# A change to a kernel

A Trainium2 kernel in raw Bass. Each change is traced through the code before it is run; then its result is given, and at the end why.

## The inputs

From the reference program:

~~~python
D_MODEL = 2048
BATCH = 1
SEQ = 256
DEPTH = 1
N_Q_HEADS = 32
N_KV_HEADS = 4
GROUP = N_Q_HEADS // N_KV_HEADS
HEAD_DIM = 64
ATTN_WIDTH = N_Q_HEADS * HEAD_DIM
KV_WIDTH = N_KV_HEADS * HEAD_DIM
WINDOW = 128
BLOCK = 128
NEG_INF = -1e30
N_BUCKETS = 32
MAX_DISTANCE = 128
LRU_WIDTH = D_MODEL
LRU_BLOCKS = 16
LRU_BLOCK_W = LRU_WIDTH // LRU_BLOCKS
CONV_WIDTH = 4
LRU_C = 8.0
D_FF = 4 * D_MODEL
EPS = 1e-6
IN_SPLITS = (LRU_WIDTH, LRU_WIDTH, ATTN_WIDTH, KV_WIDTH, KV_WIDTH, D_MODEL, D_MODEL)
IN_WIDTH = sum(IN_SPLITS)
DEPTH_2 = 2
HEAD_DIM_2 = 128
H_FOX = 6
H_DSA = 6
H_MEM = 4
D_FOX = H_FOX * HEAD_DIM_2
D_DSA = H_DSA * HEAD_DIM_2
D_MEMG = H_MEM * HEAD_DIM_2
D_MIX = D_FOX + D_DSA + D_MEMG
IDX_HEADS = 16
IDX_DIM = 64
INDEX_TOPK = 256
N_MEM = 256
Q_BLOCK = 128
ROPE_THETA = 10000.0
LN_EPS = 1e-5
ALPHA = (2 * DEPTH_2) ** 0.25
BETA = (8 * DEPTH_2) ** -0.25
NEG = -1e30
N_IN = sum(SPLITS)
_drawn_inputs = setup_inputs
def setup_inputs(seed=0):
    out = dict(first_inputs(seed))
    for name, value in second_inputs(seed + 1).items():
        if name != "x":
            out[name + "_2"] = value
    return out
def setup_inputs(seed=0):
    import zlib
    import numpy as np
    out = dict(_drawn_inputs(seed))
    spreads = {}
    factors = {'norm1_g': 8.0,
     'conv_b': 5.41,
     'lru_wa': 2.68,
     'lru_ba': 8.0,
     'lru_bx': 8.0,
     'attn_sinks': 8.0,
     'rel_bias': 3.42,
     'norm2_g': 5.761,
     'final_g': 2.689,
     'mem_2': 3.666,
     'b_forget_2': 40.752,
     'w_mem_kv_2': 3.523}
    for name, (base, spread) in spreads.items():
        noise = np.random.default_rng([zlib.crc32(name.encode()), seed]).standard_normal(out[name].shape)
        drawn = base * np.exp(spread * noise) if base else spread * noise
        out[name] = __import__('jax').numpy.asarray(drawn.astype(out[name].dtype))
    for name, factor in factors.items():
        out[name] = (out[name] * factor).astype(out[name].dtype)
    return out
~~~

## The kernel

This version passes the check below. Parts that the changes do not touch are left out, as marked.

~~~python
from collections import deque
from contextlib import ExitStack
import numpy as np
import concourse.bass as bass
from concourse import mybir
F32 = mybir.dt.float32
F32R = mybir.dt.float32r
ALU = mybir.AluOpType
ACT = mybir.ActivationFunctionType
AX = mybir.AxisListType
D = 2048
S = 256
NB = D // 128
EPS = 1e-6
LN_EPS = 1e-5
ALPHA = 4 ** 0.25
NEG = -1e30
TAKEN = -3e38
SC1 = 64 ** -0.5
SC2 = 128 ** -0.5
V_N1, V_CW, V_CB, V_BA, V_BX, V_LAM, V_N2, V_FG = 0, 16, 80, 96, 112, 128, 144, 160
V_LNG, V_LNB, V_C, V_ADA, V_SINK, V_BF = 176, 208, 240, 256, 352, 384
V_END = 396
C_ONE, C_ID, C_P64, C_P128, C_U = 0, 128, 256, 384, 512
C_COS128, C_SIN128, C_COS64, C_SIN64, C_END = 768, 1024, 1280, 1536, 1792
CH = 1024
NRAW = 5
NSP = 4
AHEAD = NSP - 1
def build(nc, d_x, d_mem, d_vec, d_cst, d_hot, d_relb, d_ada, d_lru, d_w, d_s2, d_out):
    ctx = ExitStack()
    with ctx:
        cur = [16512]
        def place(nbytes):
            at = cur[0]
            cur[0] += nbytes
            return at
        def at(name, shape, off, dt=F32):
# ... lines 39 to 43 left out
        whi = at("whi", [128, NSP, CH], o_hi, F32R)
        wlo = at("wlo", [128, NSP, CH], o_lo, F32R)
        RES = at("RES", [128, NB, S], place(NB * S * 4))
# ... lines 47 to 54 left out
        cst = at("cst", [128, C_END], place(C_END * 4))
# ... lines 56 to 65 left out
        LP = at("LP", [128, 3, 2, S], o_lp)
        PT = at("PT", [128, 2, 4, 128], o_pt)
        BT = at("BT", [128, 2, 2, S], o_bt)
        TG = at("TG", [128, 4, 512], o_tg)
        SM = at("SM", [128, 4, 6, 2], o_sm)
# ... lines 71 to 73 left out
        U = cst[:, C_U:C_U + 256]
# ... lines 75 to 78 left out
        MM = at("MM", [128, NB, S], o_a + 49152)
# ... lines 80 to 102 left out
        TK = at("TK", [128, 2, 22], o_acc + 2560)
        LF = at("LF", [128, 2, 6], o_acc + 2752)
# ... lines 105 to 113 left out
        pS2 = nc.alloc_psum_tensor("pS2", [128, 2, 512], F32)
        pS = pS2[:, 0, :]
        pT, pO, pM = (nc.alloc_psum_tensor(f"p{i}", [128, 512], F32) for i in "TOM")
# ... lines 117 to 122 left out
        def dma_sem(name):
            return ctx.enter_context(nc.semaphore(name))
# ... lines 125 to 127 left out
        def wait(e, toks):
            for sem, v in toks:
                if reached.get((e, id(sem)), 0) < v:
                    reached[(e, id(sem))] = v
                    prog[e].append(lambda eng, sem=sem, v=v: eng.wait_ge(sem, v))
        def op(e, fn, *toks):
            wait(e, toks)
            sem = sems[e]
            tok = signal(sem, 1)
            prog[e].append(lambda eng: fn(eng).then_inc(sem, 1))
            if e == "pe":
                st["pe"] = tok
            return tok
        def quiet(e, fn, *toks):
            wait(e, toks)
            prog[e].append(fn)
        def dma(e, out, in_, sem, *toks):
            wait(e, toks)
            tok = signal(sem, 16)
            prog[e].append(lambda eng: eng.dma_start(out, in_).then_inc(sem, 16))
            return tok
        def tt(e, out, a, b, o, *toks):
            return op(e, lambda g: g.tensor_tensor(out, a, b, o), *toks)
        def ts(e, out, a, s1, o1, s2, o2, *toks):
            if o2 is None:
                return op(e, lambda g: g.tensor_scalar(out, a, s1, None, o1), *toks)
            return op(e, lambda g: g.tensor_scalar(out, a, s1, s2, o1, o2), *toks)
        def stt(out, a, s, b, o0, o1, *toks):
            return op("dve", lambda g: g.scalar_tensor_tensor(out=out, in0=a, scalar=s, in1=b, op0=o0, op1=o1), *toks)
        def act(out, in_, f, *toks, **kw):
            return op("act", lambda g: g.activation(out, in_, f, **kw), *toks)
        def over(ap, n):
            a = list(ap.ap)
            return bass.AP(tensor=ap.tensor, offset=ap.offset, ap=[list(a[0]), [0, n]] + [list(z) for z in a[1:]])
# ... lines 162 to 174 left out
        st = {"dma": 0, "split": 0, "w": 0, "main": 0, "tick": 0, "pe": None, "span": 2}
# ... lines 176 to 190 left out
        def push_split():
# ... lines 192 to 203 left out
            elif kind == "ada":
                g, kt = el["g"], el["kt"]
                k = g % 2 if g < 4 else 0
                ac = acc[k]
                cs = CS[:, kt:kt + 1]
                if kt == 0:
                    t = ts("dve", ac[:, :], raw[r][:, :], cs, ALU.mult, None, None, landed[i], t_cs, *acc_free[k])
                else:
                    t = stt(ac[:, :], raw[r][:, :], cs, ac[:, :], ALU.mult, ALU.add, landed[i], ada_last[0])
                ada_last[0] = t
                release(i, [t])
                if kt == NB - 1:
                    def fold(g=g, t=t, k=k, ac=ac):
                        for j in range(8):
                            o, w = pM[:, j:j + 1], ac[:, j * 128:(j + 1) * 128]
                            f = lambda e, o=o, w=w: e.matmul(o, w, ones[:, 0:1], start=True, stop=True)
                            if j < 7:
                                quiet("pe", f, t, t_cst, *free["M"])
                            else:
                                tp = op("pe", f, t)
                        tm = tt("dve", mod[:, 8 * g:8 * g + 8], pM[:, 0:8], vec[:, V_ADA + 8 * g:V_ADA + 8 * g + 8],
                                ALU.add, tp, t_vec)
                        free["M"] = [tm]
# ... lines 227 to 230 left out
                    else:
                        defer(2, fold)
            elif kind == "mem":
# ... lines 234 to 236 left out
                wt = el["after"]()
                th = act(mh[:, 4 * q:4 * q + 4, :], src, ACT.Copy, landed[i], *wt)
                tl = tt("dve", ml[:, 4 * q:4 * q + 4, :], src, v32(mh[:, 4 * q:4 * q + 4, :]), ALU.subtract, landed[i], th, *wt)
                release(i, [th, tl])
                el["done"][q] = [th, tl]
            st["split"] += 1
        def ensure(i):
            while st["split"] <= i and st["split"] < len(stream):
                push_split()
# ... lines 246 to 260 stand in the diff
        def tick():
            st["tick"] += 1
            due = [x for x in later if x[0] <= st["tick"]]
# ... lines 264 to 269 stand in the diff
            while later:
# ... lines 271 to 277 stand in the diff
        free = {k: [] for k in ("S", "T", "O", "M", "TG0", "TG1", "TG2", "TG3", "BT0", "BT1", "PT0", "PT1",
                                "LP0", "LP1", "LP2", "SM0", "SM1", "SM2", "SM3")}
        main_free = [[] for _ in range(3)]
        steps = []
        def unit(src, u, nkc, xact, evac, mode="f", kt0=0, width=256, kc0=0):
            steps.append(("unit", dict(src=src, u=u, nkc=nkc, x=xact, evac=evac, mode=mode, kt0=kt0, width=width, kc0=kc0)))
        def call(fn):
            steps.append(("call", fn))
        def run_unit(s):
# ... lines 287 to 292 left out
            width = s["width"]
            last = None
            for c in range(s["nkc"]):
# ... lines 296 to 299 left out
                slot = el["slot"]
                mms = []
                for k in range(4):
                    kt = s["kt0"] + 4 * c + k
                    for t in x["toks"][kt]:
                        mms.append(("w", t))
                    w0 = k * width
                    def feat(col, o, kt=kt, w0=w0):
                        h, l = whi[:, slot, w0 + col:w0 + col + 128], wlo[:, slot, w0 + col:w0 + col + 128]
                        xh, xl = x["hi"][:, kt, :], x["lo"][:, kt, :]
                        mms.extend([("m", o, h, xh), ("m", o, h, xl), ("m", o, l, xh)])
                    def toks(col, n, stride, off, kt=kt, w0=w0):
                        h, l = whi[:, slot, w0 + col:w0 + col + n], wlo[:, slot, w0 + col:w0 + col + n]
                        for t in range(2):
                            o = ps[:, off + t * stride:off + t * stride + n]
                            xh = x["hi"][:, kt, t * 128:(t + 1) * 128]
                            xl = x["lo"][:, kt, t * 128:(t + 1) * 128]
                            mms.extend([("m", o, xh, h), ("m", o, xh, l), ("m", o, xl, h)])
                    if s["mode"] == "f":
                        feat(0, ps[:, 0:256])
                        feat(128, ps[:, 256:512])
# ... lines 321 to 328 stand in the diff
                        wait("pe", [m[1]])
                        continue
                    fn = lambda e, m=m, f=first, z=(c == s["nkc"] - 1 and j == endm): e.matmul(
                        m[1], m[2], m[3], start=f, stop=z, skip_group_check=True)
                    first = False
                    if j == endm:
                        last = op("pe", fn)
                    else:
                        quiet("pe", fn)
                sp_free[slot] = [last]
                if c < s["nkc"] - 1:
                    tick()
            main_free[b] = s["evac"](ps, last)
            tick()
# ... lines 343 to 346 left out
        t_vec = dma("pool", vec[:, :], d_vec, s_in)
        t_cst = dma("pool", cst[:, :], d_cst, s_in2)
        dma("pool", hot[:, :], d_hot, s_hot)
        t_hot = dma("pool", relb[:, :], d_relb, s_hot)
        s_x = dma_sem("s_x")
        t_x = dma("pool", RES[:, :, :], d_x, s_x)
# ... lines 353 to 355 left out
        t0 = act(LPS[:, 0, :], v(V_C, 16), ACT.Tanh, t_vec, scale=0.5)
        t0 = stt(LPS[:, 1, :], LPS[:, 0, :], 1.0, v(V_C, 16), ALU.add, ALU.mult, t0)
        t_cs = ts("dve", CS[:, :], LPS[:, 1, :], 0.5, ALU.mult, None, None, t0)
        def log1p_exp(tmp, z_abs, n, tz):
            e, d, s, q, p = (tmp(i) for i in range(5))
            t = act(e, z_abs, ACT.Exp, tz, scale=-1.0)
            t = ts("dve", d, e, 2.0, ALU.add, None, None, t)
            t = op("dve", lambda g: g.reciprocal(d, d), t)
            t = tt("dve", s, e, d, ALU.mult, t)
            t = tt("dve", q, s, s, ALU.mult, t)
            t = ts("dve", p, q, 1.0 / 17, ALU.mult, None, None, t)
            for k in (15, 13, 11, 9, 7, 5, 3):
                t = stt(p, p, 1.0 / k, q, ALU.add, ALU.mult, t)
# ... lines 369 to 383 left out
        def stat_sq(j, src, tok):
            k = j % 2
            tq = act(TG[:, k, :], src, ACT.Square, tok, *free[f"TG{k}"])
# ... lines 387 to 390 left out
        def stat_mm(j, src, tq):
            wt = free["S"] if j == 0 else []
            quiet("pe", lambda e: e.matmul(pS[:, 0:256], ones, src[:, 0:256], start=(j == 0), stop=False,
                                           skip_group_check=True), tq, t_cst, *wt)
            st["stat"] = op("pe", lambda e: e.matmul(pS[:, 0:256], ones, src[:, 256:512], start=False, stop=(j == 7),
                                                     skip_group_check=True), tq)
# ... lines 397 to 399 left out
        def total(bk, key, acc_, src, t_src, mark):
            for n, (x, t) in enumerate(((acc_, st[key]), (src, t_src))):
                for h in range(2):
                    tp = op("pe", lambda e, x=x, h=h, n=n: e.matmul(
                        bk[:, 0:256], ones, x[:, h * 256:(h + 1) * 256], start=(n == 0 and h == 0), stop=(n == 1 and h == 1),
                        skip_group_check=True), t, t_cst, *free["S" if bk is pS else "T"])
            st[mark] = tp
        def square_up(j, tok):
# ... lines 408 to 412 left out
            tq = act(TG[:, k, :], src, ACT.Square, tok, *free[f"TG{k}"])
# ... lines 414 to 444 left out
        def emit_h(b, kind, tr, g, sh, last_read, tmod=()):
            wh = [last_read] if last_read else []
            hi, lo, r = Hhi[:, b, :], Hlo[:, b, :], RES[:, b, :]
# ... lines 448 to 455 left out
            sl, key = tslot(b)
# ... lines 457 to 477 left out
        def x_first():
            for j in range(8):
                stat_sq(j, pair(RES, j), t_x)()
            tr = rstd(EPS)
            for j in range(8):
                xrtok.append(tt("dve", XR[:, 2 * j:2 * j + 2, :], RES[:, 2 * j:2 * j + 2, :], over(Rv, 2), ALU.mult, tr, t_x))
        def norm1():
            tm = stt(A1v[:, :], mod[:, 16:32], 1.0, v(V_N1, 16), ALU.add, ALU.mult, modtok[2], modtok[3], t_vec)
            for b in range(NB):
                restok[b] = [t_x]
                sl, key = tslot(b)
                w = tfree.get(key, free["TG2"] + free["TG3"])
                g, sh, hi, lo = A1v[:, b:b + 1], mod[:, b:b + 1], Hhi[:, b, :], Hlo[:, b, :]
# ... lines 491 to 514 left out
        def X():
# ... lines 516 to 543 left out
        def lru_gates(j):
            def f():
                w = LW[j // 2][:, :].rearrange("p (b g m) -> p b g m", b=4, g=2)
                tps = []
                for g, bk, key in ((0, pS, "S"), (1, pT, "T")):
                    for h in range(2):
                        b = 2 * j + h
                        fn = lambda e, g=g, h=h, b=b, bk=bk: e.matmul(
                            bk[:, h * 256:(h + 1) * 256], w[:, b % 4, g, :], XC[:, b, :], start=(h == 0), stop=True,
                            skip_group_check=True)
# ... lines 554 to 589 left out
        def lru_scan():
            for q in range(4):
                sl = MM[:, 4 * q:4 * q + 4, :]
                t = act(sl, sl, ACT.Sqrt, *mmtok[4 * q + 3])
                t2_ = op("dve", lambda e, q=q: e.memset(MM[:, 4 * q:4 * q + 4, 0:1], 0.5), t)
                t3 = tt("dve", XC[:, 4 * q:4 * q + 4, :], XC[:, 4 * q:4 * q + 4, :], sl, ALU.mult, t2_, t,
# ... lines 596 to 600 left out
        for j in range(8):
            unit(w_in, 8 + j, 4, X, evac_q(j))
            if j < 7:
                call(lambda j=j: defer(1, lru_gates(j)))
            if j == 6:
                call(lambda: defer(2, lru_gates(7)))
        unit(w_in, 16, 4, X, evac_copy(KT, ktok, 0))
        call(lambda: defer(1, lru_scan))
        vtok = [[]]
        def evac_tok(dst, c0, tokl, n=256):
            def f(ps, tp):
                t = act(dst[:, :, c0:c0 + n], ps[:, :].rearrange("p (t c) -> p t c", t=2), ACT.Copy, tp)
# ... lines 613 to 615 left out
        unit(w_in, 17, 4, X, evac_tok(VT, 0, vtok), mode="t")
        s_bt = [dma_sem("s_bt0"), dma_sem("s_bt1")]
        jn = [0]
        def attn_steps(heads, nk, scale, bias, out, sink=None, pre=None, outtok=None, d64=False):
            n = jn[0]
            jn[0] += 1
            nkt = nk // 128
            L = LP[:, n % 3, :, 0:nk]
            lp, pt, sm = f"LP{n % 3}", f"PT{n % 2}", f"SM{n % 4}"
            mx, nm, rs, es, rd = (SM[:, n % 4, i, :] for i in range(5))
            Tv = pT[:, 0:2 * nkt * 128].rearrange("p (a q) -> p a q", q=128)
            Pv = PT[:, n % 2, 0:2 * nkt, :]
            s = {}
            def s0():
                bi, bt = (None, []) if bias is None else bias()
                for i, (q, k, _, tk) in enumerate(heads()):
# ... lines 632 to 659 stand in the diff
                    t = tt("dve", rs, rs, es, ALU.add, t)
                t = op("dve", lambda e: e.reciprocal(rd, rs), t)
                for i in range(2):
                    t2_ = act(L[:, i, :], L[:, i, :], ACT.Copy, t, scale=rd[:, i:i + 1])
                free[sm] = [t2_]
                s["p"] = t2_
            def s2():
                for i in range(2):
                    for k in range(nkt):
                        a = i * nkt + k
# ... lines 670 to 678 stand in the diff
                    o = pO[i * 64:(i + 1) * 64, 0:128] if d64 else pO[:, i * 128:(i + 1) * 128]
                    for k in range(nkt):
                        fn = lambda e, i=i, k=k, o=o, w=hs[i][2][k]: e.matmul(
                            o, w, Pv[:, i * nkt + k, :], start=(k == 0), stop=(k == nkt - 1), skip_group_check=True)
                        tp = op("pe", fn, s["pt"], *hs[i][3], *free["O"])
                free[pt] = [tp]
                src = mirrored(pO[:, 0:128]) if d64 else pO[:, 0:256].rearrange("p (a q) -> p a q", a=2)
                t = act(out, src, ACT.Copy, tp, *(s.get("war", [])))
                free["O"] = [t]
                outtok(t)
# ... lines 689 to 692 left out
        def load_bt(b):
            def f():
                k = b % 2
                for i, h in enumerate(PERM[b]):
                    src = bass.AP(tensor=gdram.tensor, offset=h * 384, ap=[[1, 128], [1, 256]])
                    t = dma("pool", BT[:, k, i, :], src, s_bt[k], t_g, *free[f"BT{k}"])
                bt_at[b] = t
            return f
        def att_jobs():
            st["span"] = 3
            load_bt(0)()
            load_bt(1)()
            for b in range(NB):
                grp = b // 8
                for t in (0, 1):
                    nk = 128 * (t + 1)
                    def heads(b=b, t=t, nk=nk, grp=grp):
                        out = []
                        for i in range(2):
                            r = slice(64 * i, 64 * i + 64)
                            g = 2 * grp + i
                            out.append((AT[r, b, t * 128:(t + 1) * 128], KT[r, grp, 0:nk],
# ... lines 715 to 717 left out
                    def bias(b=b, t=t, nk=nk):
                        return BT[:, b % 2, :, 256 - nk:256], [bt_at[b]]
                    def pre(tok, b=b, t=t):
                        if t == 1:
                            free[f"BT{b % 2}"] = [tok]
                            if b + 2 < NB:
                                load_bt(b + 2)()
                    def done(tok, b=b):
                        ytok[b] = ytok[b] + [tok]
                    js, _ = attn_steps(heads, nk, SC1, bias, AT[:, b, t * 128:(t + 1) * 128],
                                       sink=v(V_SINK + 2 * b, 2), pre=pre, outtok=done, d64=True)
# ... lines 729 to 738 left out
        def evac_gate(j):
            def f(ps, tp):
                g0, g1, g2 = TG[:, 0, :], TG[:, 1, :], TG[:, 2, :]
# ... lines 742 to 796 left out
        def evac_yb(j):
            def f(ps, tp):
                g0, g1 = TG[:, 0, :], TG[:, 1, :]
# ... lines 800 to 851 left out
        def norm2():
            last = st["pe"]
            def head():
                tr = rstd(EPS)
# ... lines 856 to 872 left out
        def evac_ff1(f_, j):
            def f(ps, tp):
                k = f_ % 2
                a, b_ = TG[:, 2 * (j % 2), :], TG[:, 2 * (j % 2) + 1, :]
                ka, kb = f"TG{2 * (j % 2)}", f"TG{2 * (j % 2) + 1}"
# ... lines 878 to 885 left out
        def ff1(f_):
            if f_ < 2:
                call(lambda: fread.__setitem__(f_, [st["ffw"]]))
            for j in range(4):
                unit(w_f1, 4 * f_ + j, 4, X, evac_ff1(f_, j))
        def ff2(f_):
            k = f_ % 2
            for j in range(8):
                unit(w_f2, j, 2, lambda k=k: {"hi": Fh[k], "lo": Fl[k], "toks": ftok[k]},
# ... lines 895 to 902 left out
        def norm3():
            last = st["pe"]
            def head():
                tr = rstd(EPS)
                for q in range(4):
                    def blocks(q=q):
                        for b in range(q * 4, q * 4 + 4):
                            emit_h(b, "rms", tr, v(V_FG + b), None, last)
                    defer(1 + q, blocks)
            defer(1, head)
        call(norm3)
        kv_unit(0, 2, mem0, memtok0)
        kv_unit(0, 3, mem0, memtok0)
# ... lines 916 to 921 stand in the diff
            s_ = {}
            a_war = lambda: [st["a_end"]]
            call(lambda: st.__setitem__("a_end", st["pe"]))
            def evac_rope(dst, j, cc, name):
# ... lines 926 to 948 stand in the diff
                    tk[name][2 * j] = tk[name][2 * j + 1] = [t]
                    return [t]
                return f
            def evac_v(dst, j, name):
                def f(ps, tp):
                    t = act(dst[:, :, j * 256:(j + 1) * 256], ps[:, :].rearrange("p (t c) -> p t c", t=2), ACT.Copy,
                            tp, *a_war())
                    tk1[name][0] = tk1[name][0] + [t]
# ... lines 957 to 975 stand in the diff
                    bf = v(V_BF + 6 * l, 6)
                    ta = tt("dve", z, TK[:, :, 16:22], over(bf, 2), ALU.add, tw, t_vec)
                    tb = ts("dve", LF[:, :, :], z, 0.0, ALU.min, None, None, ta)
                    ta = stt(c6(0), c6(0), -1.0, c6(0), ALU.mult, ALU.max, tb)
                    p_, ta = log1p_exp(lambda i: c6(1 + i), c6(0), 12, ta)
                    lf = LF[:, :, :].rearrange("p t h -> p (t h)")
                    ta = stt(lf, p_, -2.0, lf, ALU.mult, ALU.add, ta)
                    s_["lf"] = ta
                    defer(2, sums)
                def sums():
                    ta = s_["lf"]
                    quiet("pe", lambda e: e.matmul(pM[:, 0:6], U[:, 0:128], LF[:, 0, :], start=True, stop=True,
                                                   skip_group_check=True), ta, *free["M"])
                    quiet("pe", lambda e: e.matmul(pM[:, 6:12], ones, LF[:, 0, :], start=True, stop=False,
                                                   skip_group_check=True))
                    tq = op("pe", lambda e: e.matmul(pM[:, 6:12], U[:, 0:128], LF[:, 1, :], start=False, stop=True,
                                                     skip_group_check=True))
# ... lines 993 to 1000 stand in the diff
                nk = 128 * (t + 1)
                n = jn[0]
                jn[0] += 1
                L = LP[:, n % 3, :, 0:nk]
                lp = f"LP{n % 3}"
                x_ = {}
                def s0():
                    for i in range(2):
                        r = slice(64 * i, 64 * i + 64)
                        tp = op("pe", lambda e, i=i, r=r: e.matmul(
                            pS2[:, i, 0:nk], IQ[r, b, t * 128:(t + 1) * 128], IK[r, 0:nk], start=True,
                            stop=True, skip_group_check=True), *tk["IQ"][b], s_["ik"], *free["S"])
                    sv = pS2[:, :, 0:nk]
                    ta = act(L, sv, ACT.Relu, tp, *free[lp], scale=0.125)
                    free["S"] = [ta]
                    x_["a"] = ta
                def s1():
                    ta = x_["a"]
                    for i in range(2):
                        w = TK[:, t, 2 * b + i:2 * b + i + 1]
                        if b == 0 and i == 0:
                            ta = ts("dve", sc_t[t], L[:, 0, :], w, ALU.mult, None, None, ta, s_["w"],
                                    *st.get("sc_read", []))
                        else:
                            ta = stt(sc_t[t], L[:, i, :], w, sc_t[t], ALU.mult, ALU.add, ta, x_["a"], *sctok[t])
                        sctok[t] = [ta]
                    free[lp] = [ta]
                return [s0, s1]
            def causal(ap, t, nk, reps, tok):
                pat = [[-1, nk]] if reps == 1 else [[0, reps], [-1, nk]]
                return op("pool", lambda e: e.affine_select(out=ap, in_=ap, pattern=pat, compare_op=ALU.is_ge, fill=NEG,
                                                            base=128 * t, channel_multiplier=1), *tok)
            def top_steps(t):
                nk = 128 * (t + 1)
                a = sc_t[t]
                def start():
                    sctok[t] = [causal(a, t, nk, 1, sctok[t])]
# ... lines 1038 to 1044 left out
            def big_attn(Q, K, V_, n, y0, pairs, qn, kn, vn, bias_of, nk_of, scale=SC2):
                for pr in range(pairs):
                    for t in (0, 1):
                        nk = nk_of(t)
# ... lines 1049 to 1059 left out
                        pre, bi, fb = bias_of(pr, t, nk)
                        js, sd = attn_steps(heads, nk, scale, bi, Y[:, y0 + 2 * pr:y0 + 2 * pr + 2, t * 128:(t + 1) * 128],
                                            pre=fb, outtok=done)
                        sd["war"] = [st["a_end"]]
                        jobs.append(([pre] if pre else []) + js)
            def fox_bias(pr, t, nk):
                x_ = {}
                kk = [0]
                def pre():
                    k = fx[0] % 2
                    fx[0] += 1
                    kk[0] = k
                    for i in range(2):
                        h = 2 * pr + i
                        o = pM[:, i * 256:i * 256 + 256]
                        w0, w1 = spread(LF[:, 0, h:h + 1], 128), spread(LF[:, 1, h:h + 1], 128)
                        tp = op("pe", lambda e, o=o, w0=w0, i=i: e.matmul(o[:, 0:nk], w0, U[:, 0:nk], start=(i == 0), stop=(t == 0),
                                                                     skip_group_check=True), s_["lf"], *free["M"])
                        if t:
                            tp = op("pe", lambda e, o=o, w1=w1: e.matmul(o[:, 128:256], w1, U[:, 0:128], start=False,
                                                                         stop=True, skip_group_check=True))
                    for i in range(2):
                        h = 2 * pr + i
                        td = ts("dve", BT[:, k, i, 0:nk], pM[:, i * 256:i * 256 + nk], -1.0, ALU.mult,
                                CQ[:, t, h:h + 1], ALU.add, tp, s_["cq"], *free[f"BT{k}"])
                    free["M"] = [td]
                    x_["d"] = causal(BT[:, k, :, 0:nk], t, nk, 2, [td])
                def used(tok):
                    free[f"BT{kk[0]}"] = [tok]
                return pre, (lambda: (BT[:, kk[0], :, 0:nk], [x_["d"]])), used
            def dsa_bias(pr, t, nk):
                def used(tok):
                    st["sc_read"] = [tok]
                return None, (lambda: (over(sc_t[t], 2), sctok[t])), used
            def mem_bias(pr, t, nk):
                return None, None, None
            fx = [0]
# ... lines 1097 to 1103 stand in the diff
                        jobs.append(idx_steps(t, b))
                for t in (0, 1):
                    for g in top_steps(t):
                        jobs.append([(lambda g=g: [f() for f in g])])
            for j in range(3):
                unit(w_2, c0 + 4 + j, 4, X, evac_rope(DQ, j, R128, "DQ"))
                if j == 0:
                    call(start_idx)
            for j in range(3):
                unit(w_2, c0 + 7 + j, 4, X, evac_rope(DK, j, R128, "DK"))
            for j in range(2):
                unit(w_2, c0 + 10 + j, 4, X, evac_plain(MQ, j, "MQ"))
            call(lambda: big_attn(MQ, KM, VM, 4, 12, 2, lambda h: tk["MQ"][h], lambda h: kvtok["k"][h],
                                  lambda: [*kvtok["v"][0], *kvtok["v"][1]], mem_bias, lambda t: 256))
            for j in range(3):
                unit(w_2, c0 + 12 + j, 4, X, evac_v(DV, j, "DV"), mode="t")
            call(lambda: big_attn(DQ, DK, DV, 6, 6, 3, lambda h: tk["DQ"][h], lambda h: tk["DK"][h],
                                  lambda: tk1["DV"][0], dsa_bias, lambda t: 128 * (t + 1)))
            for j in range(3):
                unit(w_2, c0 + 15 + j, 4, X, evac_plain(FQ, j, "FQ"))
            for j in range(3):
                unit(w_2, c0 + 18 + j, 4, X, evac_plain(FK, j, "FK"))
            for j in range(3):
                unit(w_2, c0 + 21 + j, 4, X, evac_v(FV, j, "FV"), mode="t")
            call(lambda: big_attn(FQ, FK, FV, 6, 0, 3, lambda h: tk["FQ"][h], lambda h: tk["FK"][h],
                                  lambda: tk1["FV"][0], fox_bias, lambda t: 128 * (t + 1)))
            yact = {"hi": Yh, "lo": Yl, "toks": [[] for _ in range(NB)]}
            def evac_silu(j):
                def f(ps, tp):
                    g0, g1, g2 = TG[:, 0, :], TG[:, 1, :], TG[:, 2, :]
                    need = 2 if j >= 0 else 0
                    while any(len(ytok[b]) < need for b in (2 * j, 2 * j + 1)):
                        advance()
                    while any(len(ytok[b]) < need for b in range(6, 12)):
                        advance()
                    t = act(g0, ps[:, :], ACT.Tanh, tp, *free["TG0"], scale=0.5)
                    t = stt(g1, g0, 1.0, ps[:, :], ALU.add, ALU.mult, t, *free["TG1"])
                    free["TG0"] = [t]
# ... lines 1142 to 1192 left out
            def norm():
# ... lines 1194 to 1206 left out
                def head():
                    tail()
                    tr = rstd(LN_EPS, st["dm2"], st["zm"])
# ... lines 1210 to 1265 left out
        pos = {i: n for n, i in enumerate(order)}
        for kind, s in steps:
            if kind == "unit":
                s["ahead"] = [order[min(pos[i] + AHEAD, len(order) - 1)] for i in s["ids"]]
        pump()
        while stream[st["split"]]["kind"] == "ada":
# ... lines 1272 to 1274 left out
        for kind, s in steps:
            if kind == "unit":
# ... lines 1277 to 1289 left out
def _strips(w, width=256):
    k, n = w.shape
    return np.ascontiguousarray(
        w.reshape(k // 512, 4, 128, n // width, width).transpose(3, 0, 2, 1, 4)).reshape(n // width, k // 512, 128, 4 * width)
def _cols(a):
    return np.asarray(a).reshape(-1, 128).T
def _constants():
    f = np.float32
    c = np.zeros((128, C_END), f)
    c[:, C_ONE:C_ONE + 128] = 1
    i = np.arange(128)
    c[i, C_ID + i] = 1
    c[i ^ 32, C_P64 + i] = 1
    c[i ^ 64, C_P128 + i] = 1
    c[:, C_U:C_U + 256] = i[:, None] <= np.arange(256)[None, :]
    for d, cc, cs in ((128, C_COS128, C_SIN128), (64, C_COS64, C_SIN64)):
        half = d // 2
        inv = (f(10000.0) ** (-np.arange(half, dtype=f) / f(half))).astype(f)
        ang = (np.arange(S, dtype=f)[None, :] * inv[:, None]).astype(f).astype(np.float64)
        row = i % d
        c[:, cc:cc + S] = np.cos(ang)[row % half]
        c[:, cs:cs + S] = np.sin(ang)[row % half] * np.where(row < half, -1.0, 1.0)[:, None]
    hot = np.zeros((32, 384), f)
    rel = np.arange(128)
    big = 16 + (np.log(np.maximum(rel, 1).astype(f) / f(16)) / f(np.log(8.0)) * f(16)).astype(np.int32)
    bucket = np.where(rel < 16, rel, np.minimum(big, 31))
    hot[bucket, 255 - rel] = 1
    return c, hot
def kernel(**inp):
# ... lines 1319 to 1321 left out
    a = {k: np.asarray(x) for k, x in inp.items()}
    heads = np.concatenate([[b, 8 + b] if b < 8 else [8 + b, 16 + b] for b in range(16)])
    qcols = (heads[:, None] * 64 + np.arange(64)[None]).ravel()
    xT = lambda z: np.ascontiguousarray(z[0].T.reshape(NB, 128, S).transpose(1, 0, 2))
# ... lines 1326 to 1329 left out
    rep = lambda z: np.broadcast_to(np.asarray(z).reshape(1, -1), (128, np.asarray(z).size))
    o["vec"] = np.ascontiguousarray(np.concatenate([
# ... lines 1332 to 1334 left out
    o["cst"], o["hot"] = _constants()
    o["relb"] = np.ascontiguousarray(a["rel_bias"])
    o["ada"] = np.ascontiguousarray(a["w_ada"][0].reshape(NB, 128, 12, CH).transpose(2, 0, 1, 3))
    lru = np.stack([a["lru_wa"][0], a["lru_wx"][0]], axis=1)
    o["lru"] = np.ascontiguousarray(lru.reshape(4, 4, 2, 128, 128).transpose(0, 3, 1, 2, 4)).reshape(4, 128, CH)
    order = np.concatenate([np.arange(0, 2048), 4096 + qcols, np.arange(6144, 6656), np.arange(2048, 4096),
                            np.arange(6656, 10752)])
    o["w_in"] = _strips(w_in[:, order])
    o["w_lru_out"] = _strips(a["w_lru_out"][0])
    o["w_attn_out"] = _strips(a["w_attn_out"][0][qcols])
    o["w_out"] = _strips(a["w_out"][0])
    o["w_ff1"] = _strips(a["w_ff1"][0])
    o["w_ff2"] = _strips(a["w_ff2"][0])
    o["w_kv"] = np.concatenate([_strips(a["w_mem_kv_2"][l]) for l in range(2)])
# ... lines 1349 to 1357 stand in the diff
    for name, z in o.items():
        arrays[f"in_{name}"] = z
        ap[name] = nc.dram_tensor(f"in_{name}", z.shape, _mybir.dt.from_np(z.dtype), kind="ExternalInput").ap()
    out = nc.dram_tensor("out_0", (128, NB, S), F32, kind="ExternalOutput").ap()
    d_w = {"in": ap["w_in"], "lru_out": ap["w_lru_out"], "attn_out": ap["w_attn_out"], "out": ap["w_out"],
           "ff1": ap["w_ff1"], "ff2": ap["w_ff2"], "kv": ap["w_kv"], "in2": ap["w_in2"], "out2": ap["w_out2"]}
    build(nc, ap["x"], ap["mem"], ap["vec"], ap["cst"], ap["hot"], ap["relb"], ap["ada"], ap["lru"], d_w, ap["w_s2"], out)
    r_ = _run(nc, [arrays], core_ids=[0])
    got = r_.results[0]["out_0"]
    return np.ascontiguousarray(got.transpose(1, 0, 2).reshape(D, S).T).reshape(1, S, D)
~~~

## The check

Each version is built for the chip and then run in the instruction-level simulator with its race detector on. The run must end, and the outputs must be finite and agree with the reference within bounds. A version can fail by a data race, a semaphore race, a deadlock, NaN or inf, wrong values, a read of memory that it has not written, or a refusal by the build. The simulator fills memory that was never written with NaN and refuses most reads of bytes that still belong to an earlier tile. The race detector takes semaphore waits and drains, with what follows from them, as order. Queue order serves between TensorE's matmuls and transposes, except in the row-tile case below; on another engine it does not order a compute instruction's write after an earlier compute instruction's read, whatever the distance. It also counts as data races, when nothing orders them, two engines on one PSUM bank and 32-partition quadrant, reads included; two matmuls from different row tiles of one tiling mode into one bank and quadrant; and two Pool instructions in which different Q7 cores both read or both write the same 16 partitions, the cores being counted from each operand's start partition. A wait on an engine's compute instruction covers its earlier compute instructions. Most reads of SBUF or PSUM bytes last written under another tensor's name are refused, padding included.

## Change 1, to the kernel above

~~~diff
--- before.py
+++ after.py
@@ -246,15 +246,25 @@
         jobs = deque()
         flight = []
         later = []
+        subs = []
+        def rest_of(r):
+            for n, fn in enumerate(f for f in r or () if f):
+                subs.append((st["tick"] + 1 + n, fn))
+        def run_subs(upto=None):
+            while subs and (upto is None or min(x[0] for x in subs) <= upto):
+                x = min(subs, key=lambda x: x[0])
+                subs.remove(x)
+                x[1]()
         def advance():
+            run_subs()
             for j in list(flight):
-                j["steps"][j["at"]]()
+                rest_of(j["steps"][j["at"]]())
                 j["at"] += 1
                 if j["at"] == len(j["steps"]):
                     flight.remove(j)
             if jobs:
                 j = {"steps": jobs.popleft(), "at": 0}
-                j["steps"][0]()
+                rest_of(j["steps"][0]())
                 j["at"] = 1
                 if j["at"] < len(j["steps"]):
                     flight.append(j)
@@ -264,6 +274,7 @@
             for x in due:
                 later.remove(x)
                 x[1]()
+            run_subs(st["tick"])
             if st["tick"] % st["span"] == 0:
                 advance()
         def flush_later():
@@ -271,7 +282,7 @@
                 later.sort(key=lambda x: x[0])
                 later.pop(0)[1]()
         def drain_jobs():
-            while jobs or flight:
+            while jobs or flight or subs:
                 advance()
         def defer(n, fn):
             later.append((st["tick"] + n, fn))
@@ -321,8 +332,10 @@
                     elif s["mode"] == "t":
                         toks(0, 256, 256, 0)
                     else:
-                        feat(0, ps[:, 0:256])
-                        toks(128, 22, 32, 256)
+                        h, l = whi[:, slot, w0:w0 + width], wlo[:, slot, w0:w0 + width]
+                        xh, xl = x["hi"][:, kt, :], x["lo"][:, kt, :]
+                        o = ps[0:width, 0:256]
+                        mms.extend([("m", o, h, xh), ("m", o, h, xl), ("m", o, l, xh)])
                 endm = max(j for j, m in enumerate(mms) if m[0] == "m")
                 for j, m in enumerate(mms):
                     if m[0] == "w":
@@ -632,28 +645,33 @@
                     fn = lambda e, q=q, k=k, i=i: e.matmul(pS2[:, i, 0:nk], q, k, start=True, stop=True,
                                                            skip_group_check=True)
                     tp = op("pe", fn, *tk, *free["S"])
-                sv = pS2[:, :, 0:nk]
-                if bi is None:
-                    t = ts("dve", L, sv, scale, ALU.mult, None, None, tp, *free[lp])
-                else:
-                    t = stt(L, sv, scale, bi, ALU.mult, ALU.add, tp, *bt, *free[lp])
-                s["bias_read"] = t
-                free["S"] = [t]
-                if pre:
-                    pre(t)
-                if sink is None:
-                    t = op("dve", lambda e: e.tensor_reduce(nm, L, AX.X, ALU.max, negate=True), t, *free[sm])
-                else:
-                    t = op("dve", lambda e: e.tensor_reduce(mx, L, AX.X, ALU.max), t, *free[sm])
-                    t = tt("dve", mx, mx, sink, ALU.max, t, t_vec)
-                    t = ts("dve", nm, mx, -1.0, ALU.mult, None, None, t)
-                    s["es"] = tt("dve", es, sink, nm, ALU.add, t)
-                for i in range(2):
-                    te = op("act", lambda e, i=i: e.activation(L[:, i, :], L[:, i, :], ACT.Exp, bias=nm[:, i:i + 1],
-                                                               accum_out=rs[:, i:i + 1]), t)
-                if sink is not None:
-                    te = act(es, es, ACT.Exp, s["es"])
-                s["e"] = te
+                def logits():
+                    sv = pS2[:, :, 0:nk]
+                    if bi is None:
+                        t = ts("dve", L, sv, scale, ALU.mult, None, None, tp, *free[lp])
+                    else:
+                        t = stt(L, sv, scale, bi, ALU.mult, ALU.add, tp, *bt, *free[lp])
+                    s["bias_read"] = t
+                    free["S"] = [t]
+                    if pre:
+                        pre(t)
+                    if sink is None:
+                        t = op("dve", lambda e: e.tensor_reduce(nm, L, AX.X, ALU.max, negate=True), t, *free[sm])
+                    else:
+                        t = op("dve", lambda e: e.tensor_reduce(mx, L, AX.X, ALU.max), t, *free[sm])
+                        t = tt("dve", mx, mx, sink, ALU.max, t, t_vec)
+                        t = ts("dve", nm, mx, -1.0, ALU.mult, None, None, t)
+                        s["es"] = tt("dve", es, sink, nm, ALU.add, t)
+                    s["nm"] = t
+                def exps():
+                    t = s["nm"]
+                    for i in range(2):
+                        te = op("act", lambda e, i=i: e.activation(L[:, i, :], L[:, i, :], ACT.Exp, bias=nm[:, i:i + 1],
+                                                                   accum_out=rs[:, i:i + 1]), t)
+                    if sink is not None:
+                        te = act(es, es, ACT.Exp, s["es"])
+                    s["e"] = te
+                return [logits, exps] if st["span"] > 2 else [lambda: (logits(), exps())]
             def s1():
                 t = s["e"]
                 if sink is not None:
@@ -670,9 +688,11 @@
                         fn = lambda e, i=i, k=k, a=a: e.transpose(Tv[:, a, :], L[:, i, k * 128:(k + 1) * 128], ident)
                         tp = op("pe", fn, s["p"], t_cst, *free["T"])
                 free[lp] = [tp]
-                t = act(Pv, Tv, ACT.Copy, tp, *free[pt])
-                free["T"] = [t]
-                s["pt"] = t
+                def copy():
+                    t = act(Pv, Tv, ACT.Copy, tp, *free[pt])
+                    free["T"] = [t]
+                    s["pt"] = t
+                return [copy]
             def s3():
                 hs = heads()
                 for i in range(2):
@@ -916,6 +936,7 @@
         call(flush_later)
         memtok1 = [None] * 4
         mem1 = {"hi": Mh1, "lo": Ml1}
+        s_rot = dma_sem("s_rot")
         def layer(l):
             tk = {n: [[] for _ in range(8)] for n in ("DQ", "DK", "FQ", "FK", "MQ", "IQ")}
             tk1 = {n: [[]] for n in ("DV", "FV")}
@@ -926,23 +947,23 @@
                 def f(ps, tp):
                     g0, g1, g2 = TG[:, 0, :], TG[:, 1, :], TG[:, 2, :]
                     t = act(g0, ps[:, :], ACT.Copy, tp, *free["TG0"])
-                    def rest(t=t):
-                        pm = cst[:, cc[0]:cc[0] + 128]
-                        tq = op("pe", lambda e: e.matmul(pM[:, :], pm, g0, start=True, stop=True), t, *free["M"])
+                    half = cc[0]
+                    for r in range(0, 128, 2 * half):
+                        dma("pool", g2[r:r + half, :], g0[r + half:r + 2 * half, :], s_rot, t, *free["TG2"])
+                        tr = dma("pool", g2[r + half:r + 2 * half, :], g0[r:r + half, :], s_rot)
+                    def rest():
                         v3 = lambda a: a.rearrange("p (b s) -> p b s", b=2)
                         t1_ = tt("dve", v3(g1), v3(g0), over(cst[:, cc[1]:cc[1] + 256], 2), ALU.mult, t, *free["TG1"])
-                        t2_ = tt("dve", v3(g2), v3(pM[:, :]), over(cst[:, cc[2]:cc[2] + 256], 2), ALU.mult, tq,
-                                 *free["TG2"])
-                        free["M"] = [t2_]
-                        free["TG0"] = [tq, t1_]
+                        t2_ = tt("dve", v3(g2), v3(g2), over(cst[:, cc[2]:cc[2] + 256], 2), ALU.mult, tr)
+                        free["TG0"] = [tr, t1_]
                         t3 = tt("dve", pair(dst, j), g1, g2, ALU.add, t1_, t2_, *a_war())
                         free["TG1"] = free["TG2"] = [t3]
                         tk[name][2 * j] = tk[name][2 * j + 1] = [t3]
-                    defer(1, rest)
+                    defer(3, rest)
                     return [t]
                 return f
-            R64 = (C_P64, C_COS64, C_SIN64)
-            R128 = (C_P128, C_COS128, C_SIN128)
+            R64 = (32, C_COS64, C_SIN64)
+            R128 = (64, C_COS128, C_SIN128)
             def evac_plain(dst, j, name):
                 def f(ps, tp):
                     t = act(pair(dst, j), ps[:, :], ACT.Copy, tp, *a_war())
@@ -957,19 +978,30 @@
                     return [t]
                 return f
             def evac_small(ps, tp):
-                g0, g1, g2 = TG[:, 0, 0:256], TG[:, 1, 0:256], TG[:, 2, 0:256]
-                t = act(g0, ps[:, 0:256], ACT.Copy, tp, *free["TG0"])
-                tw = act(TK[:, :, :], ps[:, 256:320].rearrange("p (t c) -> p t c", t=2)[:, :, 0:22], ACT.Copy, tp)
+                g0, g1, g2 = TG[0:86, 0, 0:256], TG[:, 1, 0:256], TG[:, 2, 0:256]
+                t = act(g0, ps[0:86, 0:256], ACT.Copy, tp, *free["TG0"])
                 def rest():
-                    pm = cst[:, C_P64:C_P64 + 128]
-                    tq = op("pe", lambda e: e.matmul(pM[:, 0:256], pm, g0, start=True, stop=True), t, *free["M"])
-                    t1_ = tt("dve", g1, g0, cst[:, C_COS64:C_COS64 + 256], ALU.mult, t, *free["TG1"])
-                    t2_ = tt("dve", g2, pM[:, 0:256], cst[:, C_SIN64:C_SIN64 + 256], ALU.mult, tq, *free["TG2"])
+                    k0 = TG[0:64, 0, 0:256]
+                    same, swap = (over(cst[0:64, c:c + 64], 2) for c in (C_ID, C_P64))
+                    quiet("pe", lambda e: e.matmul(pM[:, 0:256], same, k0, start=True, stop=True, skip_group_check=True),
+                          t, t_cst, *free["M"])
+                    tq = op("pe", lambda e: e.matmul(pM[:, 256:512], swap, k0, start=False, stop=True,
+                                                     skip_group_check=True))
+                    t1_ = tt("dve", g1, pM[:, 0:256], cst[:, C_COS64:C_COS64 + 256], ALU.mult, tq, *free["TG1"])
+                    t2_ = tt("dve", g2, pM[:, 256:512], cst[:, C_SIN64:C_SIN64 + 256], ALU.mult, tq, *free["TG2"])
                     free["M"] = [t2_]
-                    free["TG0"] = [tq, t1_]
                     t3 = tt("dve", IK[:, :], g1, g2, ALU.add, t1_, t2_)
                     free["TG1"] = free["TG2"] = [t3]
                     s_["ik"] = t3
+                def turn():
+                    for n in range(2):
+                        tq = op("pe", lambda e, n=n: e.transpose(pM[:, n * 86:n * 86 + 86], TG[0:86, 0, n * 128:n * 128 + 128],
+                                                                 cst[0:86, C_ID:C_ID + 86]), t, *free["M"])
+                    free["TG0"] = [tq]
+                    tw = act(TK[:, :, :], pM[:, 0:172].rearrange("p (t c) -> p t c", t=2)[:, :, 64:86], ACT.Copy, tq)
+                    free["M"] = [tw]
+                    defer(1, lambda: logs(tw))
+                def logs(tw):
                     s_["w"] = ts("dve", TK[:, :, 0:16], TK[:, :, 0:16], 0.25, ALU.mult, None, None, tw)
                     c6 = lambda i: SMALL[:, i, 0:12]
                     z = c6(0).rearrange("p (t h) -> p t h", t=2)
@@ -993,8 +1025,9 @@
                     tc = op("dve", lambda e: e.tensor_copy(CQ[:, :, :], pM[:, 0:12].rearrange("p (t h) -> p t h", t=2)), tq)
                     free["M"] = [tc]
                     s_["cq"] = tc
-                defer(1, rest)
-                return [tw]
+                defer(2, rest)
+                defer(3, turn)
+                return [t]
             sc_t = [SC[:, 0:128], SC[:, 128:384]]
             sctok = [[], []]
             def idx_steps(t, b):
@@ -1097,7 +1130,7 @@
             c0 = 32 * l
             for j in range(4):
                 unit(w_2, c0 + j, 4, X, evac_rope(IQ, j, R64, "IQ"))
-            unit(d_s2, l, 4, X, evac_small, mode="s", width=150)
+            unit(d_s2, l, 4, X, evac_small, mode="s", width=86)
             def start_idx():
                 for t in (0, 1):
                     for b in range(8):
@@ -1349,9 +1382,9 @@
     r = lambda s, n: np.arange(s, s + n)
     main = np.concatenate([r(6150, 1024), r(3078, 768), r(3846, 768), r(7254, 512), r(4614, 768), r(0, 768),
                            r(768, 768), r(1536, 768), r(5382, 768), r(7766, 512), r(2304, 768)])
-    small = np.concatenate([r(7174, 64), r(7174, 64), r(7238, 16), r(3072, 6)])
+    small = np.concatenate([r(7174, 64), r(7238, 16), r(3072, 6)])
     o["w_in2"] = np.concatenate([_strips(a["w_in_2"][l][:, main]) for l in range(2)])
-    o["w_s2"] = np.concatenate([_strips(a["w_in_2"][l][:, small], 150) for l in range(2)])
+    o["w_s2"] = np.concatenate([_strips(a["w_in_2"][l][:, small], 86) for l in range(2)])
     o["w_out2"] = np.concatenate([_strips(a["w_out_2"][l]) for l in range(2)])
     nc = _bacc.Bacc("TRN2", target_bir_lowering=False, num_devices=1)
     arrays, ap = {}, {}
~~~

### Trace

1. The diff, hunk by hunk.
 - `subs`, `rest_of`, `run_subs`: a step may return functions, which are emitted at later ticks or at the next `advance()`.
 - `tick`, `drain_jobs`: run or await those functions.
 - Mode "s": one feature-major product into `ps[0:width, 0:256]`.
 - `attn_steps` s0: matmuls stay; `logits` and `exps` move to later ticks. s2: the PSUM-to-SBUF copy of `pT` moves likewise.
 - `s_rot`: new DMA semaphore.
 - `evac_rope`: the half swap goes by Pool DMAs TG0 to TG2; `rest` moves to defer 3.
 - `evac_small`: 86 rows in TG0, two matmuls and two transposes through `pM`, then `logs`.
 - Width 150 becomes 86 in the unit, the column list and the strips.

2. Ticks of the new queue. With span 3, an advance at tick 30 runs s0 and files `logits` at 31 and `exps` at 32. At 33 the advance begins with `run_subs()`, so `s["e"]` exists before s1. With span 2 the single lambda is filed for 31, before the advance at 32. A repeated `advance()` from a drain loop flushes first. s2's `copy` is filed for tick+1, and s3 comes one advance later, so `s["pt"]` is set. s1 and s3 return None as far as printed.

3. Does `rest_of` call something that is not a function? The top jobs return `[f() for f in g]`, a list of return values. `if f` drops None. `start` only assigns `sctok[t]`; the other members are in lines left out. idx s0, s1 and fox `pre` return None.

4. Is `free["S"]` stale between s0 and `logits`? A second writer of `pS2` emitted in that gap would miss the wait. An advance starts only one new job, but a fox job's s0 is its second step and runs in the flight loop. Beside it the new job's first step is the next fox `pre`, which touches `pM` and `BT`. After the last fox job nothing with a leading s0 follows: layer 1's idx jobs are queued only after `evac_silu` has advanced until every `ytok` is filled. From dsa to fox the order is s0, then `pre`, one advance apart. idx, top, mem and dsa each start one per advance, with `run_subs()` in front. No double write is found in `pS2`.

5. The other rings under the later emission. `logits` of job n waits `free[lp]`, n%3; job n-3's s2 ran one advance earlier. `free[sm]`, n%4, comes from s1 of n-4. `copy` waits `free[pt]`, n%2, from s3 of n-2, also earlier. The next s2 writes `pT` only after the flush has emitted `copy` and set `free["T"]`. Fox `pre` of job k+1 takes BT slot (k+1)%2, last read by k-1's `logits`, emitted by then, and its `used` has renewed the token. `load_bt(b + 2)` is called from `logits` of t=1; `bt_at[b+2]` is needed by an s0 in the next block but one. All hold.

6. Mode "s". `w0` = 0, 86, 172, 258 in a 344-column strip; `h` is [128, 86], `xh` [128, 256], output 86 partitions by 256. The first matmul starts and clears quadrants 0 to 2 of the bank; all later ones add to the same area. `_strips(…, 86)` gives (1, 4, 128, 344) per layer. Columns are 64 keys, 16 index weights, 6 forget gates. Evacuation reads exactly `ps[0:86, 0:256]`, all written.

7. `evac_rope`, trips. R64: r = 0 and 64, four DMAs, 64 counts; R128: r = 0, two DMAs, 32 counts. Rows 0..31 receive 32..63 and back, then the upper half: the map i^32. R128 gives i^64. These are the old permutation matrices.

8. Can `s_rot` be met by another unit's increments? Unit j waits for the running total after its own last DMA, so all of its DMAs must have landed, provided unit j+1 has issued none. Unit j+1's DMAs wait for its ACT copy `t`, which waits `free["TG0"] = [tr, t1_]`, hence the full total. The list is renewed in time: evac at tick T, `rest` at T+3, next evac at T+4. Within a unit the DMAs write disjoint rows, and only the total is waited on, which is the condition the Trainium skill's DMA page sets for data having landed.

9. Is TG2 free when the DMA writes it, now that the write has moved earlier and to another queue? Inside the rope sequence `free["TG2"] = [t3]` follows the last read. For the first unit, `emit_h` may have used the slot; its wait list is left out. Yet the DMA waits `t`, which waits `tp`, and the unit's matmuls wait the tokens of all 16 H blocks, any made from that slot included. That closes it. The in-place `g2 * sin` waits `tr`; `t3` waits both products.

10. `evac_small`, schedule. At T the ACT copy writes TG0 rows 0..85 after `free["TG0"]`. At T+2 `rest`, at T+3 `turn`, at T+4 `logs`, at T+6 `sums`. The next rope evac is at T+4, after `turn` set `free["TG0"] = [tq]`; that PE token also covers the earlier matmul reads. `start_idx` runs after tick T+5, so `s_["ik"]` and `s_["w"]` exist. idx uses no forget gates.

11. Values and bits of `rest`. `same` has column m equal to unit vector m%64, so `pM[:, 0:256]` holds the keys twice; `swap` has row i^32 for column i below 64, the rotated pair. The first matmul clears the whole bank over 128 partitions; the second, start=False, meets clear bits in columns 256..511 and overwrites. Both use one row tile, K=64 from partition 0. Each DVE product has one PSUM input, and `tq` follows both matmuls.
 Is the 3-D stationary `[[row, 64], [0, 2], [1, 64]]` legal? Dim 0 steps one row, the later dims are element steps, which the Trainium skill's SBUF page admits. It also gives operands four-dimensional patterns. A builder check on stationary rank is not printed; it stays a small risk.

12. `turn`. Input [86, 128], identity [86, 86], outputs `pM[:, 0:86]` and `pM[:, 86:172]`, fp32. They wait `free["M"] = [t2_]`, which covers `t1_`, the earlier DVE read. The second transpose may clear bits, not data. ACT reads columns 64..85 of each half into `TK`, 22 wide: weights 0..15, gates 16..21, as `logs` expects. `free["M"] = [tw]` then guards `sums`. `IK`'s overwrite in layer 1 waits PE work later than all layer-0 reads.

13. Could anything hang? Pool now waits on ACT and DVE tokens, but every token is created before the wait that names it, in one serial emission. No cycle arises.

14. Nothing that fails was found. The riskiest new access is the Pool DMA into TG2 under a shared `s_rot`; the line that closes it is `free["TG0"] = [tr, t1_]`, with `rest` at T+3, before the next evac at T+4. Left over are the doubled stationary pattern and the unseen returns of `top_steps`. The forecast is a pass.

Verdict before the run: it passes the check (chance of passing: 82 in 100).

### Result

The version was refused by the build.

~~~text
AssertionError: matmul: the stationary operand (lhsT) lowers to [[1792, 64], [0, 2], [1, 64]], which must be a [K, M] pattern with exactly one free dimension (got 3 dims including the partition dim); slice or rearrange lhsT so its free dims merge (the compiler back end: "RHS AP can only have one free dimension")
  line 1397, in kernel: build(nc, ap["x"], ap["mem"], ap["vec"], ap["cst"], ap["hot"], ap["relb"], ap["ada"], ap["lru"], d_w, ap["w_s2"], out)
  line 1318, in build: block.tensor(play("pe"))
  line 1317, in <lambda>: return lambda eng: [f(eng) for f in prog[e]] and None
  line 986, in <lambda>: quiet("pe", lambda e: e.matmul(pM[:, 0:256], same, k0, start=True, stop=True, skip_group_check=True),
~~~

## Trying a fix

Step 11 raised this pattern and passed it. `over(…, 2)` makes `same` and `swap` `[[1792, 64], [0, 2], [1, 64]]`; a stationary operand may have one free dimension. Each 64-column block must instead feed both partition halves of `pM` by separate matmuls. No other printed stationary operand newly carries two.

~~~diff
--- before.py
+++ after.py
@@ -983,9 +983,9 @@
                 def rest():
                     k0 = TG[0:64, 0, 0:256]
-                    same, swap = (over(cst[0:64, c:c + 64], 2) for c in (C_ID, C_P64))
-                    quiet("pe", lambda e: e.matmul(pM[:, 0:256], same, k0, start=True, stop=True, skip_group_check=True),
-                          t, t_cst, *free["M"])
-                    tq = op("pe", lambda e: e.matmul(pM[:, 256:512], swap, k0, start=False, stop=True,
-                                                     skip_group_check=True))
+                    for n, c in enumerate((C_ID, C_P64)):
+                        for h in range(2):
+                            tq = op("pe", lambda e, n=n, c=c, h=h: e.matmul(
+                                pM[64 * h:64 * h + 64, n * 256:n * 256 + 256], cst[0:64, c:c + 64], k0, start=(n == 0),
+                                stop=True, skip_group_check=True), t, t_cst, *free["M"])
                     t1_ = tt("dve", g1, pM[:, 0:256], cst[:, C_COS64:C_COS64 + 256], ALU.mult, tq, *free["TG1"])
                     t2_ = tt("dve", g2, pM[:, 256:512], cst[:, C_SIN64:C_SIN64 + 256], ALU.mult, tq, *free["TG2"])
~~~

Each stationary slice is now [64, 64] with one free dimension. The two identity products clear quadrants 0 and 1, then 2 and 3; the swap products overwrite columns 256 to 511 with clear bits. All four share the row tile at partition 0, and the last `tq` covers them. The message arose after all emission had ended, so `rest_of` met no bad return. The main risk left is a race or wrong value that the refusal hid. Chance of passing: 80 in 100.

The patched version passed the check.

The run confirms four matmuls with plain 64-column slices, results and order included; the patched version was not run on a chip. The patch cures the fault for the check, adds no needless wait and gives up only the two-matmul form. In the cause, "must instead feed both partition halves" is too strong: a doubled 128-column table would serve too. The forecast's "after all emission had ended" rests partly on left-out lines.

## Why change 1 failed

The deciding rule comes from the builder's message: the stationary operand is a [K, M] pattern whose free dims merge into one. A step of 0 cannot merge with the unit step after it. Before the change, `w_s2` carried the 64 key columns twice, so the data was already doubled, and `pm = cst[:, C_P64:C_P64 + 128]` was a plain slice.

On a chip. The build refuses this version, so no program exists and nothing reaches a chip.

The trace in hindsight. Step 11 went wrong. It wrote down the exact pattern, asked whether it was legal, and then took the SBUF page's allowance for later element steps as an answer for a matmul's stationary operand. The rule it borrowed is about where an operand's partitions come from; how many free dims lhsT may have is a separate question. The unanswered part was left as "a small risk", and step 14 forecast a pass.

The printed code gave a warning. Its other printed uses of `over` feed DVE operands, such as `over(cst[:, cc[1]:cc[1] + 256], 2)`, while most printed stationary operands are plain slices with one free dim, for example `whi[:, slot, w0 + col:w0 + col + 128]`. The broadcast one in `fox_bias`, `spread(LF[:, 0, h:h + 1], 128)`, comes from another helper, whose lines are left out.

Step 10's schedule agrees with the printed `defer` calls, and the patched version keeps it.

To carry over. When a change gives a matmul a broadcast or otherwise rearranged stationary operand, write out its pattern and check that its free dims merge into one. A helper that serves VectorE operands does not show that lhsT accepts the same pattern.
